# A change to a kernel

A Trainium2 kernel in Tile. Each change is traced through the code before it is run; then its result is given, and at the end why.

## The inputs

From the reference program:

~~~python
D_MODEL = 1024
BATCH = 1
SEQ = 1024
DEPTH = 1
HEAD_DIM = 64
DIFF_HEADS = 4
DIFF_WIDTH = DIFF_HEADS * 2 * HEAD_DIM
NSA_HEADS = 8
NSA_KV_HEADS = 2
NSA_GROUP = NSA_HEADS // NSA_KV_HEADS
NSA_WIDTH = NSA_HEADS * HEAD_DIM
NSA_KV_WIDTH = NSA_KV_HEADS * HEAD_DIM
CMP_BLOCK = 32
CMP_STRIDE = 16
CMP_HIDDEN = 128
SEL_BLOCK = 64
SEL_TOPN = 16
WINDOW = 512
N_GATES = 3 * NSA_HEADS
Q_BLOCK = 128
SEL_Q_BLOCK = 32
MIX_WIDTH = DIFF_WIDTH + NSA_WIDTH
D_FF = -(-8 * D_MODEL // (3 * 256)) * 256
N_ALIBI = DIFF_HEADS + NSA_HEADS
LN_EPS = 1e-5
RMS_EPS = 1e-5
NEG_INF = -1e30
DEEPNORM_ALPHA = (2.0 * DEPTH) ** 0.25
DEEPNORM_BETA = (8.0 * DEPTH) ** -0.25
OFF_DQ = 0
OFF_DK = OFF_DQ + DIFF_WIDTH
OFF_DV = OFF_DK + DIFF_WIDTH
OFF_NQ = OFF_DV + DIFF_WIDTH
OFF_CK = OFF_NQ + NSA_WIDTH
OFF_CV = OFF_CK + NSA_KV_WIDTH
OFF_SK = OFF_CV + NSA_KV_WIDTH
OFF_SV = OFF_SK + NSA_KV_WIDTH
OFF_WK = OFF_SV + NSA_KV_WIDTH
OFF_WV = OFF_WK + NSA_KV_WIDTH
N_IN = OFF_G + N_GATES
~~~

The reference program's inputs, by name, type and shape:

~~~text
x: float32 [1, 1024, 1024]
w_in: float32 [1, 1024, 2840]
diff_lq1: float32 [1, 64]
diff_lk1: float32 [1, 64]
diff_lq2: float32 [1, 64]
diff_lk2: float32 [1, 64]
diff_subln_g: float32 [1, 128]
cmp_pe_k: float32 [1, 32, 64]
cmp_w1_k: float32 [1, 2048, 128]
cmp_w2_k: float32 [1, 128, 64]
cmp_pe_v: float32 [1, 32, 64]
cmp_w1_v: float32 [1, 2048, 128]
cmp_w2_v: float32 [1, 128, 64]
w_out: float32 [1, 1024, 1024]
ln1_g: float32 [1, 1024]
ln1_b: float32 [1, 1024]
w_gate: float32 [1, 1024, 2816]
w_up: float32 [1, 1024, 2816]
w_down: float32 [1, 2816, 1024]
ln2_g: float32 [1, 1024]
ln2_b: float32 [1, 1024]
~~~

## The kernel

This version passes the check below. Parts that the changes do not touch are left out, as marked.

~~~python
import math
from contextlib import ExitStack
import numpy as np
import concourse.bass as bass
import concourse.tile as tile
from concourse import mybir
from concourse.masks import make_identity
from concourse._compat import with_exitstack
F32 = mybir.dt.float32
F32R = mybir.dt.float32r
AF = mybir.ActivationFunctionType
ALU = mybir.AluOpType
AX = mybir.AxisListType
P = 128
T = 1024
DM = 1024
NB = T // P
KT = DM // P
DFF = 2816
NF = DFF // P
NCMP = 63
WIN_BLOCKS = 5
AHEAD = 1.25
BACK_LATER = 60
FILL_LATER = 2000
BIG = 1.0e30
ALPHA = float(np.float32(2.0 ** 0.25))
LAM_INIT = 0.8 - 0.6 * math.exp(-0.3 * 0)
SLOPES = [float(v) for v in (2.0 ** (-8.0 * (np.arange(12) + 1) / 12)).astype(np.float32)]
EPS = 1e-5
@with_exitstack
def layer_kernel(ctx: ExitStack, tc: tile.TileContext, xT, x, w_t, w_vg, w_dv, lam_in, subln,
                 pe, w1, w2, w_out, ln1, w_gate, w_up, w_down, ln2, out):
    nc = tc.nc
    const = ctx.enter_context(tc.tile_pool(name="const", bufs=1))
    big = ctx.enter_context(tc.tile_pool(name="big", bufs=8))
    slots = ctx.enter_context(tc.tile_pool(name="slots", bufs=1))
    psum = ctx.enter_context(tc.tile_pool(name="psum", bufs=1, space=bass.MemoryType.PSUM))
    dram = ctx.enter_context(tc.tile_pool(name="dram", bufs=1, space=bass.MemoryType.DRAM))
    def ps_s():
        return psum.tile([P, 512], F32, tag="S", name="psS", bufs=2)
    def ps_t():
        return psum.tile([P, 512], F32, tag="T", name="psT", bufs=3)
    def ps_o():
        return psum.tile([P, 512], F32, tag="O", name="psO", bufs=1)
    def ps_m():
        return psum.tile([P, 512], F32, tag="M", name="psM", bufs=2)
    def slot(n, dt=F32R):
        return slots.tile([P, 1024], dt, tag=f"slot{n}", name=f"slot{n}", bufs=1)
    def w_tile(dt=F32R):
        return slots.tile([P, 1024], dt, tag="w", name="w", bufs=5)
    mix_d = dram.tile([NB, P, KT, P], F32, name="mix_d")
    wo_d = dram.tile([2, 4, P, 1024], F32, name="wo_d")
    x1_d = dram.tile([NB, P, DM], F32, name="x1_d")
    a_d = dram.tile([NF // 2, 7, P, 512], F32, name="a_d")
    t_d = dram.tile([NF // 2, 7, P, 512], F32, name="t_d")
    def split(src, hi, lo, l_eng="dve"):
        nc.scalar.copy(hi, src)
        eng = nc.vector if l_eng == "dve" else nc.gpsimd
        eng.tensor_sub(lo, src, hi.bitcast(F32))
    def load_split(src, hi, lo, n=1024, l_eng="dve", land=None, pieces=1):
        raw = land or w_tile(F32)
        for k in range(pieces):
            cs = slice(k * n // pieces, (k + 1) * n // pieces)
            nc.sync.dma_start(raw[:, cs], src[:, cs])
            split(raw[:, cs], hi[:, cs], lo[:, cs], l_eng)
        return hi, lo
    def load_split_here(src, hi, lo, l_eng="dve", order=(0,)):
        n = 1024 // len(order)
        for k in order:
            raw = lo[:, k * n:(k + 1) * n].bitcast(F32)
            nc.sync.dma_start(raw, src[:, k * n:(k + 1) * n])
            split(raw, hi[:, k * n:(k + 1) * n], lo[:, k * n:(k + 1) * n], l_eng)
        return hi, lo
    def w_tiles():
        lo = w_tile()
        return w_tile(), lo
    def big_tile(dt=F32R):
        return big.tile([P, 2, 1024], dt, tag="big", name="big")
    def big_tiles():
        t = big_tile()
        return [t[:, 0, :], t[:, 1, :]]
    def mm3(acc, ah, al, bh, bl, first, last, more=False):
        nc.tensor.matmul(acc, lhsT=ah, rhs=bh, start=first, stop=False, skip_group_check=more)
        nc.tensor.matmul(acc, lhsT=ah, rhs=bl, start=False, stop=False, skip_group_check=more)
        nc.tensor.matmul(acc, lhsT=al, rhs=bh, start=False, stop=last, skip_group_check=more)
    ident = const.tile([P, P], F32, name="ident")
    make_identity(nc, ident)
    mhalf = const.tile([P, 8], F32, name="mhalf")
    nc.gpsimd.memset(mhalf, -0.5)
    def rsqrt(dst, src, mul):
        n = src.shape[-1]
        nc.gpsimd.tensor_scalar(dst, src, mul, EPS, op0=ALU.mult, op1=ALU.add)
        nc.gpsimd.tensor_tensor(dst, dst, mhalf[:, :n], op=ALU.pow)
    xs = {}
    def load_x(hf, kp, pieces=1):
        xs[hf, kp] = load_split(xT[hf, kp], *big_tiles(), land=slot((0, 1, 6, 7)[kp], F32), pieces=pieces)
    def x_at(k, t0, n):
        hf, c = divmod(t0, 512)
        c += (k % 2) * 512
        return [v[:, c:c + n] for v in xs[hf, k // 2]]
    with ExitStack() as ctx_a:
        pa = ctx_a.enter_context(tc.tile_pool(name="pa", bufs=1))
        def small(shape, tag, bufs, dt=F32):
            return pa.tile(shape, dt, tag=tag, name=tag, bufs=bufs)
        def proj_rows(parts, n, i, ps):
            for wh, wl, k0, nk in parts:
                for kk in range(nk):
                    k = k0 + kk
                    mm3(ps[:, :n], *x_at(k, i * P, P), wh[:, kk * n:(kk + 1) * n], wl[:, kk * n:(kk + 1) * n],
                        k == 0, k == KT - 1)
                    yield 0.33
        def move(dst, src):
            nc.sync.dma_start(dst.bitcast(F32), src.bitcast(F32))
        def evac_k(out):
            def f(hf, ps):
                cs = slice(hf * 512, (hf + 1) * 512)
                for g in range(2):
                    own = slice(g * 64, g * 64 + 64)
                    other = slice(64 - g * 64, 128 - g * 64)
                    nc.scalar.copy(out[g][own, cs], ps[own])
                    nc.vector.tensor_sub(out[g][other, cs], ps[own], out[g][own, cs].bitcast(F32))
            return f
        def evac_q(q, scale, ps):
            nc.scalar.activation(q[0][:, 0:512], ps, AF.Copy, scale=scale)
            nc.vector.scalar_tensor_tensor(q[0][:, 512:1024], ps, scale, q[0][:, 0:512].bitcast(F32),
                                           op0=ALU.mult, op1=ALU.subtract)
            move(q[1][0:64, :], q[0][64:128, :])
            move(q[1][64:128, :], q[0][64:128, :])
            move(q[0][64:128, :], q[0][0:64, :])
        w2s = const.tile([P, 2, 64], F32, name="w2s")
        pes = const.tile([P, 2, 16], F32, name="pes")
        kcc = [const.tile([P, 64], F32R, name=f"kcc{g}") for g in range(2)]
        vcc = [const.tile([P, P], F32R, name=f"vcc{g}") for g in range(2)]
# ... lines 135 to 180 left out
        def evac_c(A):
            def f(hf, ps):
                for g in range(2):
                    src = ps[g * 64:g * 64 + 64]
                    c0 = hf * 512
                    nc.scalar.copy(A[g][0:64, c0:c0 + 512], src)
                    if hf == 0:
                        nc.vector.tensor_copy(A[g][64:128, 0:511], src[:, 1:512])
                    else:
                        nc.vector.tensor_copy(A[g][64:128, 511:1023], src)
            return f
        dsel = pa.tile([P, 1024], F32, tag="dsel", name="dsel", bufs=1)
        dwin = pa.tile([P, 640], F32, tag="dwin", name="dwin", bufs=1)
        qscale = pa.tile([P, 12], F32, tag="qscale", name="qscale", bufs=1)
        valid = pa.tile([P, 8], F32, tag="valid", name="valid", bufs=1)
        lam = pa.tile([P, 4], F32, tag="lam", name="lam", bufs=1)
        g08 = pa.tile([P, 1], F32, tag="g08", name="g08", bufs=1)
        gates = pa.tile([P, 8, 24], F32, tag="gates", name="gates", bufs=1)
        def masks():
# ... lines 200 to 223 left out
            nc.vector.tensor_sub(lam[:, 0:1], lam[:, 3:4], lam[:, 2:3])
            nc.vector.tensor_scalar(lam[:, 0:1], lam[:, 0:1], -LAM_INIT, None, op0=ALU.add)
            nc.sync.dma_start(g08, subln)
            nc.vector.tensor_scalar(g08, g08, 1.0 - LAM_INIT, None, op0=ALU.mult)
        def q_of(qt, i, a):
            q = qt[1 + i // 4][a]
            c = (i % 4) * P
            return q[:, c:c + P], q[:, 512 + c:512 + c + P]
        def scores(q, k, k0, width, dist, slope, m, t):
            n = (width + 511) // 512
            w = width // n
            for h in range(n):
                ps = ps_s()
                ks = slice(k0 + h * w, k0 + (h + 1) * w)
                nc.tensor.matmul(ps[:, :w], lhsT=q[0], rhs=k[:, ks], start=True, stop=False)
                nc.tensor.matmul(ps[:, :w], lhsT=q[1], rhs=k[:, ks], start=False, stop=True)
                if h == 0 and n == 2:
                    m0 = pa.tile([P, 1], F32, tag="m0", name="m0", bufs=4)
                nc.vector.tensor_tensor_reduce(out=t[:, h * w:(h + 1) * w], in0=ps[:, :w],
                                               in1=dist[:, h * w:(h + 1) * w], scale=slope,
                                               scalar=3.0e38 if h == 0 else m0, op0=ALU.add, op1=ALU.min,
                                               accum_out=m if h == n - 1 else m0)
        def t_tiles(width):
            if width <= 512:
                t = pa.tile([P, 1024], F32, tag="t", name="t", bufs=6)
                return [t[:, 0:512], t[:, 512:1024]]
            return [pa.tile([P, 1024], F32, tag="t", name="t", bufs=6) for _ in range(2)]
        def exps(t, width, m, r):
            nc.scalar.activation(t[:, :width], t[:, :width], AF.Exp, bias=m, scale=-1.0, accum_out=r)
        def pt_tile():
            return pa.tile([P, 1024], F32R, tag="pt", name="pt", bufs=3)
        def transposed(srcs, rows=P):
            tp = ps_t()
            for n, s in enumerate(srcs):
                nc.tensor.transpose(tp[:rows, n * P:(n + 1) * P], s, ident)
            w = len(srcs) * P
            pt = pt_tile().rearrange("p (h n) -> p h n", h=2)
            if rows == P:
                split(tp[:, :w], pt[:, 0, :w], pt[:, 1, :w])
            else:
                nc.scalar.copy(pt[0:rows, 0, :w], tp[0:rows, :w])
                nc.vector.tensor_sub(pt[rows:2 * rows, 0, :w], tp[0:rows, :w], pt[0:rows, 0, :w].bitcast(F32))
            return pt
        def nsa_units(p, qt, K, V):
            g = p // 2
# ... lines 269 to 271 left out
            def cmp_front(hf):
                pc = pa.tile([P, 2, 4, 64], F32, tag="pc", name="pc", bufs=2)
                ps = ps_s()
                for a in range(2):
                    for i4 in range(4):
                        q = q_of(qt, hf * 4 + i4, a)
                        o = ps[:, (a * 4 + i4) * 64:(a * 4 + i4 + 1) * 64]
                        nc.tensor.matmul(o, lhsT=q[0], rhs=kcc[g], start=True, stop=False)
                        nc.tensor.matmul(o, lhsT=q[1], rhs=kcc[g], start=False, stop=True)
                st = small([P, 3, 2, 4], "cst", 2)
                nc.scalar.copy(pc.rearrange("p a i n -> p (a i n)"), ps)
                nc.gpsimd.affine_select(pc, pc, pattern=[[0, 2], [P, 4], [-16, 64]], base=hf * 512 - 31,
                                        channel_multiplier=1, compare_op=ALU.is_ge, fill=BIG)
# ... lines 285 to 340 left out
        def diff_units(h, qt, kd, V):
            slope = SLOPES[h]
            state = {}
            def make(i):
                hf, i4 = divmod(i, 4)
                width = (i + 1) * P
                ts = []
                def front():
                    m = small([P, 2], "m", 4)
                    if i4 == 0:
                        state["r0", hf] = small([P, 4], "r0", 2)
                    r0, r1 = state["r0", hf][:, i4:i4 + 1], small([P, 1], "r1", 4)
                    ts.extend(t_tiles(width))
                    for c in range(2):
                        scores(q_of(qt, i, c), kd[c], 0, width, dsel[:, 1024 - width:], slope, m[:, c:c + 1], ts[c])
                        exps(ts[c], width, m[:, c:c + 1], r1 if c else r0)
                    nc.vector.reciprocal(r1, r1)
                    nc.vector.scalar_tensor_tensor(r1, r0, lam[:, 0:1], r1, op0=ALU.mult, op1=ALU.mult)
                    cut = width * 5 // 8
                    nc.vector.scalar_tensor_tensor(ts[0][:, :cut], ts[1][:, :cut], r1, ts[0][:, :cut],
                                                   op0=ALU.mult, op1=ALU.add)
                    nc.gpsimd.tensor_scalar(ts[1][:, cut:width], ts[1][:, cut:width], r1, None, op0=ALU.mult)
                    nc.gpsimd.tensor_add(ts[0][:, cut:width], ts[0][:, cut:width], ts[1][:, cut:width])
                def back(fill):
                    if i4 == 0:
                        state["orow"] = small([P, 4, P], "od", 2)
                        state["ss"] = small([P, 4], "ss", 2)
                    orow, ss = state["orow"], state["ss"]
                    po = ps_o()
                    for j4 in range(0, i + 1, 4):
                        js = range(j4, min(j4 + 4, i + 1))
                        pt = transposed([ts[0][:, j * P:(j + 1) * P] for j in js])
                        for n, j in enumerate(js):
                            v = V[j // 2][:, (j % 2) * 512 + (h % 2) * 256:(j % 2) * 512 + (h % 2 + 1) * 256]
                            nc.tensor.matmul(po[:, :256], lhsT=pt[:, 0, n * P:(n + 1) * P], rhs=v,
                                             start=(j == 0), stop=False)
                            nc.tensor.matmul(po[:, :256], lhsT=pt[:, 1, n * P:(n + 1) * P], rhs=v,
                                             start=False, stop=(j == i))
                        fill((j4 + len(js)) / (i + 1))
                    tmp = small([P, P], "ms", 2)
                    nc.scalar.copy(tmp, po[:, 128:256])
                    nc.vector.tensor_add(orow[:, i4, :], po[:, 0:128], tmp)
                    nc.scalar.activation(tmp, orow[:, i4, :], AF.Square, accum_out=ss[:, i4:i4 + 1])
                    if i4 == 3:
                        late.append(lambda: finish(orow, ss, state["r0", hf]))
                def finish(orow, ss, r0):
                    nc.vector.tensor_mul(r0, r0, r0)
                    nc.vector.tensor_scalar(r0, r0, EPS, None, op0=ALU.mult)
                    nc.vector.scalar_tensor_tensor(ss, ss, 1.0 / P, r0, op0=ALU.mult, op1=ALU.add)
                    nc.gpsimd.tensor_tensor(ss, ss, mhalf[:, :4], op=ALU.pow)
                    nc.vector.tensor_mul(orow, orow, ss.unsqueeze(2).to_broadcast([P, 4, P]))
                    tp = ps_t()
                    for n in range(4):
                        nc.tensor.transpose(tp[:, n * P:(n + 1) * P], orow[:, n, :], ident)
                    for n in range(2):
                        md = small([P, 256], "tmp", 3)
                        nc.scalar.activation(md, tp[:, n * 256:(n + 1) * 256], AF.Copy, scale=g08)
                        b = hf * 4 + n * 2
                        nc.sync.dma_start(mix_d[b:b + 2, :, h, :].rearrange("i p t -> p i t"),
                                          md.rearrange("p (i t) -> p i t", t=P))
                return front, back, 2.0 * (i + 1) + 1
            return [make(i) for i in range(NB)]
        def proj_steps(w, hf, done):
            ps = ps_m()
            for k in range(KT):
                ks = slice(k * P, (k + 1) * P)
                mm3(ps, w[0][:, ks], w[1][:, ks], *x_at(k, hf * 512, 512), k == 0, k == KT - 1)
                yield 0.65
            done(hf, ps)
        def k_fill(n, where, out, halves=(0, 1)):
            def steps():
                if 0 in halves:
                    out.extend([slot(m) for m in where])
                    out.append(load_split(w_t[n], *w_tiles(), l_eng="pool", pieces=2))
                for hf in halves:
                    yield from proj_steps(out[2], hf, evac_k(out))
            return steps, 5.2 * len(halves)
        def q_tile():
            return pa.tile([P, 1024], F32R, tag="q", name="q", bufs=4)
        def q_fill(n, hf, qt, tiles=w_tiles):
            def steps():
                if hf == 0:
                    qt.append(load_split(w_t[n], *tiles(), l_eng="pool", pieces=2))
                w = qt[0]
                def done(_, ps):
                    q = [q_tile() for _ in range(2)]
                    evac_q(q, qscale[:, n - 4:n - 3], ps)
                    qt.append(q)
                yield from proj_steps(w, hf, done)
            return steps, 5.2
        def dv_fill(pair, where, out, blocks):
            def steps():
                parts = [(*load_split(w_dv[pair, :, kk, :], *w_tiles(), l_eng="pool", pieces=2), 4 * kk, 4) for kk in range(2)]
                for i in blocks:
                    if i % 2 == 0:
                        out.append(slot(where[i // 2]))
                    ps = ps_m()
                    yield from proj_rows(parts, 256, i, ps)
                    dst = out[i // 2][:, (i % 2) * 512:(i % 2 + 1) * 512].rearrange("p (h s e) -> p h s e", h=2, s=2)
                    split(ps[:, :256].rearrange("p (h e) -> p h e", h=2), dst[:, :, 0, :], dst[:, :, 1, :])
            return steps, 2.61 * len(blocks)
        acc, wo, lnp = [None] * NB, {}, []
        def wo_copy(nh):
            def steps():
                for kp in range(KT // 2):
                    nc.sync.dma_start(wo_d[nh, kp], w_out[nh, kp])
                    yield 0.0
            return steps, 0.0
        def wo_fill(nh):
            def steps():
                for kp in range(KT // 2):
                    wo[nh, kp] = load_split_here(wo_d[nh, kp], *big_tiles(), l_eng="pool", order=(0, 1))
                yield 0.0
            return steps, 0.0
        mix_rows = {}
        def out_start(i):
            acc[i] = slot((8, 9, 10, 11, 4, 2, 3, 5)[i], F32)
            nc.sync.dma_start(acc[i], x[i * P:(i + 1) * P, :])
            mix_rows[i] = load_split_here(mix_d[i].rearrange("p k t -> p (k t)"), *w_tiles(),
                                           "dve" if i < 4 else "pool", order=(1, 0))
        def out_half(i, nh, ps):
            m = mix_rows[i]
            cs = slice(nh * 512, (nh + 1) * 512)
            for k in (4, 5, 6, 7, 0, 1, 2, 3):
                ks = slice(k * P, (k + 1) * P)
                ws = slice((k % 2) * 512, (k % 2 + 1) * 512)
                w = wo[nh, k // 2]
                mm3(ps, m[0][:, ks], m[1][:, ks], w[0][:, ws], w[1][:, ws], k == 4, k == 3)
                yield 0.65
            nc.vector.scalar_tensor_tensor(acc[i][:, cs], acc[i][:, cs], ALPHA, ps, op0=ALU.mult, op1=ALU.add)
        def norm1(i, **kw):
            layer_norm(acc[i], **kw)
            nc.sync.dma_start(x1_d[i], acc[i])
        def out_fill(i, normed):
            def steps():
                out_start(i)
                for nh in range(2):
                    yield from out_half(i, nh, ps_m())
                if normed:
                    norm1(i)
            return steps, 10.4
        def norm_params(src):
            lnp[:] = [slot(0, F32), slot(1, F32)]
            for n in range(2):
                nc.sync.dma_start(lnp[n], src[n].unsqueeze(0).to_broadcast([P, DM]))
        def layer_norm(y, store=None, vector_only=False, st=None):
            if st is None:
                st = norm_stats(y, None, 1)
            norm_stats(y, st, 0)
            mv = const.tile([P, 4], F32, tag="mv", name="mv", bufs=2)
            nc.vector.bn_aggr(mv[:, 0:2], st)
            rsqrt(mv[:, 2:3], mv[:, 1:2], 1.0)
            if vector_only:
                for hf in range(2):
                    cs = slice(hf * 512, (hf + 1) * 512)
                    nc.vector.scalar_tensor_tensor(y[:, cs], y[:, cs], mv[:, 0:1], lnp[0][:, cs],
                                                   op0=ALU.subtract, op1=ALU.mult)
                    nc.vector.scalar_tensor_tensor(y[:, cs], y[:, cs], mv[:, 2:3], lnp[1][:, cs],
                                                   op0=ALU.mult, op1=ALU.add)
                    if store is not None:
                        nc.sync.dma_start(store[:, cs], y[:, cs])
                return
            nc.vector.tensor_scalar(mv[:, 3:4], mv[:, 0:1], mv[:, 2:3], -1.0, op0=ALU.mult, op1=ALU.mult)
            nc.scalar.activation(y, y, AF.Identity, bias=mv[:, 3:4], scale=mv[:, 2:3])
            nc.gpsimd.tensor_mul(y, y, lnp[0])
            nc.vector.tensor_add(y, y, lnp[1])
            if store is not None:
                nc.sync.dma_start(store, y)
        def norm_stats(y, st, hf):
            if st is None:
                st = const.tile([P, 2, 6], F32, tag="st", name="st", bufs=4)
            nc.vector.bn_stats(st[:, hf, :], y[:, hf * 512:(hf + 1) * 512])
            return st
        def ln_fill(rows):
            def steps():
                norm_params(ln1)
                for i in rows:
                    norm1(i)
                yield 0.0
            return steps, 0.0
        def t_tile(dt=F32R):
            return pa.tile([P, 1024], dt, tag="t", name="t", bufs=6)
# ... lines 523 to 534 left out
        w3.append(load_split(w_t[2], t_tile(), t_tile(), land=slot(9, F32), l_eng="pool", pieces=2))
# ... lines 536 to 542 left out
        A = [[t_tile(F32) for _ in range(2)] for _ in range(2)]
        K = [[slot(0), slot(1)], []]
# ... lines 545 to 556 left out
        vd = [[], []]
        first_q = q_fill(4, 0, qn[0], lambda: [q_tile(), q_tile()])[0]()
        next(first_q)
        parts = []
# ... lines 561 to 568 left out
        V = [[slot(n) for n in sl] for sl in ((2, 3), (4, 5))]
        for i in range(NB):
            if i == 3:
                for c in range(2):
                    compress_out(c, gelu[c])
            ps = ps_t()
            for _ in proj_rows(parts, 280, i, ps):
                pass
            for n in range(4):
                kind, g = divmod(n, 2)
                dst = V[kind][g][:, i * P:(i + 1) * P]
                split(ps[:, n * 64:(n + 1) * 64], dst[:, 0:64], dst[:, 64:128])
            nc.scalar.activation(gates[:, i, :], ps[:, 256:280], AF.Exp, scale=-1.0)
        nc.vector.tensor_scalar(gates, gates, 1.0, None, op0=ALU.add)
        nc.vector.reciprocal(gates, gates)
        for h in range(8):
            nc.vector.tensor_mul(gates[:, :, 3 * h], gates[:, :, 3 * h], valid)
        def nsa(p):
            return lambda: nsa_units(p, qn[p], K[p // 2], [V[0][p // 2], V[1][p // 2]])
        made = {}
        def diff(h, first=0, last=NB):
            def f():
                if h not in made:
                    made[h] = diff_units(h, qd[h], kd[h], vd[h // 2])
                return made[h][first:last]
            return f
        def qf(p, hf):
            return q_fill(4 + p, hf, qn[p])
        def kf(hf):
            return k_fill(3, (6, 7), K[1], (hf,))
        def qdf(h, hf, tiles=w_tiles):
            return q_fill(8 + 2 * h, hf, qd[h], tiles)
        def kdf(h, hf):
            return k_fill(9 + 2 * h, ((0, 1), (2, 4))[h % 2], kd[h], (hf,))
        def dvf(pair, blocks):
            return dv_fill(pair, ((8, 9, 10, 11), (6, 7, 3, 5))[pair], vd[pair], blocks)
        held = []
        def finish_held():
            while held:
                held.pop(0)()
        def held_fill():
            def steps():
                tc.cur_priority -= FILL_LATER
                finish_held()
                tc.cur_priority += FILL_LATER
                yield 0.0
            return steps, 0.0
        phases = [
            (nsa(0), [qf(0, 1), kf(0), qf(1, 0), kf(1)], 1, 0, 1),
            (nsa(1), [qf(1, 1), dvf(0, range(8)), wo_copy(0), qf(2, 0)], 1, 0, 1),
            (nsa(2), [qf(2, 1), kdf(0, 0), wo_copy(1), qf(3, 0), kdf(0, 1)], 1, 0, 1),
            (nsa(3), [qf(3, 1), kdf(1, 0), qdf(0, 0), kdf(1, 1)], 1, 0, 1),
            (diff(0), [qdf(0, 1), dvf(1, range(4)), qdf(1, 0)], 1, 0, 1),
            (diff(1), [qdf(1, 1), dvf(1, range(4, 8)), kdf(2, 0), kdf(2, 1), qdf(2, 0)], 1, 0, 1),
            (diff(2, 0, 4), [kdf(3, 0), kdf(3, 1), qdf(3, 0)], 0, 0, 2),
            (diff(3, 0, 4), [qdf(2, 1)], 0, 0, 2),
            (diff(2, 4), [wo_fill(0), qdf(3, 1), wo_fill(1), held_fill(), out_fill(0, False), out_fill(1, False)], 0, 0, 2),
            (diff(3, 4), [ln_fill((0, 1)), out_fill(2, True), out_fill(3, True)], 0, 0, 2),
        ]
        pending = []
        def finish_unit(pump):
            held.extend(late)
            late.clear()
            if pending:
                back, base, size = pending.pop(0)
                tc.cur_priority += BACK_LATER
                back(lambda part: pump and pump(base + part * size))
                tc.cur_priority -= BACK_LATER
            finish_held()
        for make, fillers, due, after, look in phases:
            units = make()
            total = sum(u[2] for u in units[:-1])
            due_cost = sum(f[1] for f in fillers[:due])
            rate = sum(f[1] for f in fillers) / total if after == 0 else sum(f[1] for f in fillers[due:]) / (total - after)
            queue = [f[0] for f in fillers]
            run = {"gen": None, "spent": 0.0, "closed": 0}
            def pump(at, first=0):
                if after:
                    goal = due_cost * min(1.0, at / after) + max(0.0, at - after) * rate
                else:
                    goal = at * rate * AHEAD
                while run["spent"] < goal or run["closed"] < first:
                    if run["gen"] is None:
                        if not queue:
                            return
                        run["gen"] = queue.pop(0)()
                    tc.cur_priority += FILL_LATER
                    c = next(run["gen"], None)
                    tc.cur_priority -= FILL_LATER
                    if c is None:
# ... lines 659 to 675 left out
    pb = ctx.enter_context(tc.tile_pool(name="pb", bufs=1, reuse_waits="tile"))
    LO, HI = slice(0, 512), slice(512, 1024)
    def x_tile(name):
        return [pb.tile([P, 4, 512], F32R, tag=name, name=name)]
    def x_big():
        return [big_tile().rearrange("p a (b n) -> p (a b) n", n=512)]
    def x_slots(n):
        return [w_tile().rearrange("p (k n) -> p k n", n=512) for _ in range(n)]
    X = {n: (x_tile(f"x{n}h"), x_tile(f"x{n}l")) for n in ("11", "21")}
    def x_put(name, i, rows):
        tp = ps_t()
        for k in range(4):
            nc.tensor.transpose(tp[:, k * P:(k + 1) * P], rows[:, k * P:(k + 1) * P], ident)
        src = tp.rearrange("p (k t) -> p k t", t=P)
        h, l = X[name]
        n = 4 // len(h)
        cs = slice((i % 4) * P, (i % 4 + 1) * P)
        for j in range(len(h)):
            split(src[:, j * n:(j + 1) * n], h[j][:, :, cs], l[j][:, :, cs])
    def half_tile(n):
        return pb.tile([P, 512], F32, tag=f"half{n}", name=f"half{n}")
    def x_sums(i):
        b11, b21 = acc[i - 4][:, LO], acc[i - 4][:, HI]
        b12, b22 = acc[i][:, LO], acc[i][:, HI]
        t3, t2 = half_tile(2 * (i % 2)), half_tile(2 * (i % 2) + 1)
        nc.vector.tensor_sub(b11, b12, b11)
        nc.vector.tensor_sub(t3, b22, b12)
        x_put("T3", i, t3)
        nc.vector.tensor_sub(t2, b22, b11)
        x_put("T2", i, t2)
        nc.gpsimd.tensor_sub(b21, b21, t2)
    def out_half_now(i, nh, ps):
        for _ in out_half(i, nh, ps):
            pass
    for i in (4, 5):
        out_start(i)
    for i in range(4):
        x_put("11", i, acc[i][:, LO])
        x_put("21", i, acc[i][:, HI])
        if i == 2:
            for nh in range(2):
                out_half_now(4, nh, ps_s())
            norm1(4)
    for n in ("T3", "T2"):
        X[n] = (x_tile(f"x{n}h"), x_tile(f"x{n}l"))
    for nh in range(2):
        out_half_now(5, nh, ps_m())
    x_sums(4)
    norm1(5)
    for i in (6, 7):
        out_start(i)
        out_half_now(i, 0, ps_s())
    x_sums(5)
    X["22"] = (x_big(), x_big())
    out_half_now(6, 1, ps_m())
    norm1(6)
    for i in (4, 5):
        x_put("22", i, acc[i][:, HI])
    out_half_now(7, 1, ps_m())
    x_sums(6)
    norm1(7, vector_only=True)
    x_put("22", 6, acc[6][:, HI])
    turns = {"banks": 0, "gate": 0}
    def banks():
        turns["banks"] += 1
        return [ps_s(), ps_s(), ps_m(), ps_m()] if turns["banks"] % 2 else [ps_o(), ps_t(), ps_t(), ps_t()]
    def product(bank, op, name, more=False):
        for k in range(4):
            n = 4 // len(X[name][0])
            bh, bl = (t[k // n][:, k % n, :] for t in X[name])
            ks = slice(k * P, (k + 1) * P)
            mm3(bank, op[0][:, ks], op[1][:, ks], bh, bl, not more and k == 0, k == 3, more)
    def one_op(n, src):
        t = slot(n)
        split(src, t[:, LO], t[:, HI])
        return t[:, LO], t[:, HI]
    def two_ops(raw):
        t = big_tiles()
        split(raw, *t)
        return [[v[:, part] for v in t] for part in (LO, HI)]
    def gate_up(u, w, f, sa):
        raw1, raw2 = slot((6, 7)[u % 2], F32), slot(0, F32) if u % 2 else w_tile(F32)
        nc.sync.dma_start(raw1, w[f])
        nc.sync.dma_start(raw2, w[f + 1])
        a11, a12, a21, a22 = raw1[:, LO], raw1[:, HI], raw2[:, LO], raw2[:, HI]
        c11, c12, c21, u_ = banks()
        places = (5, 10, 9) if u == 1 else (4, 2, 3)
        o11, o12 = two_ops(raw1)
        product(c11, o11, "11")
        nc.scalar.copy(sa, c11)
        product(c11, o12, "21", True)
        yield c11
        sb, sc = half_tile(2), half_tile(3)
        nc.vector.tensor_sub(a21, a11, a21)
        o3 = one_op(places[0], a21)
        yield
        nc.vector.tensor_sub(a21, a22, a21)
        nc.vector.tensor_add(a11, a21, a11)
        nc.vector.tensor_sub(a12, a12, a21)
        o1, o4 = two_ops(raw1)
        o2 = one_op(places[1], a21)
        o22 = one_op(places[2], a22)
        product(c21, o3, "T3")
        nc.scalar.copy(sb, c21)
        product(c12, o1, "T1")
        nc.scalar.copy(sc, c12)
        nc.gpsimd.tensor_add(sb, sb, sc)
        product(c12, o4, "22", True)
        product(u_, o2, "T2")
        nc.vector.tensor_add(sa, u_, sa)
        nc.gpsimd.tensor_add(sb, sb, sa)
        nc.vector.tensor_add(sc, c12, sa)
        product(c21, o22, "T4", True)
        nc.vector.tensor_add(sa, c21, sa)
        yield (c11, sc), (sa, sb)
    def gate_tile():
        turns["gate"] += 1
        return slot((1, 8, 5)[(turns["gate"] - 1) % 3], F32)
    def down_weights(p):
        f1, f2 = slot(11, F32), slot(9, F32)
        nc.sync.dma_start(f1, w_down[2 * p])
        nc.sync.dma_start(f2, w_down[2 * p + 1])
        for n, t in ((0, f1[:, LO]), (1, f2[:, LO]), (2, f2[:, HI])):
            nc.sync.dma_start(t_d[p, n], t)
        nc.vector.tensor_sub(f1[:, HI], f2[:, HI], f1[:, HI])
        nc.vector.tensor_add(f1[:, LO], f1[:, HI], f1[:, LO])
        nc.vector.tensor_sub(f2[:, HI], f2[:, HI], f1[:, LO])
        nc.vector.tensor_sub(f2[:, LO], f2[:, LO], f1[:, LO])
        for n, t in ((1, f2[:, HI]), (2, f1[:, LO]), (3, f1[:, HI]), (4, f2[:, LO])):
            nc.sync.dma_start(t_d[p, 2 + n], t)
    def hidden_operands(p, g):
        a11, a21, a12, a22 = g[0][:, LO], g[0][:, HI], g[1][:, LO], g[1][:, HI]
        q0, q1 = slot(10, F32), slot(11, F32)
        nc.sync.dma_start(a_d[p, 0], a11)
        nc.sync.dma_start(a_d[p, 1], a12)
        nc.sync.dma_start(a_d[p, 2], a22)
        nc.vector.tensor_sub(a21, a11, a21)
        nc.vector.tensor_sub(q0[:, LO], a22, a21)
        nc.vector.tensor_add(q0[:, HI], q0[:, LO], a11)
        nc.vector.tensor_sub(q1[:, LO], a12, q0[:, LO])
        for n, t in ((3, a21), (2, q0[:, LO]), (1, q0[:, HI]), (4, q1[:, LO])):
            nc.sync.dma_start(a_d[p, 2 + n], t)
    for p in range(NF // 2):
        f = 2 * p
        g = [gate_tile() for _ in range(2)]
        gate, up = gate_up(f, w_gate, f, half_tile(0)), gate_up(f + 1, w_up, f, half_tile(1))
        next(gate)
        if p == 0:
            x_sums(7)
            X["T1"] = (x_big(), x_big())
            next(up)
        next(gate)
        if p == 0:
            for i in range(4, 8):
                x_put("T1", i, acc[i - 4][:, LO])
            x_put("22", 7, acc[7][:, HI])
            X["T4"] = (x_slots(2), x_slots(2))
            for i in range(4):
                x_put("T4", i, acc[i][:, HI])
        for t, cs in zip(g, next(gate)):
            for c, part in zip(cs, (LO, HI)):
                nc.scalar.activation(t[:, part], c, AF.Silu)
        if p > 0:
            next(up)
            down_weights(p - 1)
        next(up)
        cu = next(up)
        for n in range(2):
            for c, part in zip(cu[n], (LO, HI)):
                eng = nc.vector if (n, part) == (0, LO) else nc.gpsimd
                eng.tensor_mul(g[n][:, part], c, g[n][:, part])
        hidden_operands(p, g)
    down_weights(NF // 2 - 1)
    A_AT = {1: 0, 2: 1, 4: 2, 5: 3, 6: 4, 7: 5, 3: 6}
    B_AT = {1: 0, 2: 1, 3: 2, 5: 3, 6: 4, 7: 5, 4: 6}
    n_step = [0]
    X_TAGS = ["x11h", "x11l", "x21h", "x21l", "xT3h", "xT3l", "xT2h", "xT2l"]
    PLACES = X_TAGS[:6] + ["big"] * 4 + X_TAGS[6:] + ["big"] * 4
    def place():
        n_step[0] += 1
        return PLACES[(n_step[0] - 1) % len(PLACES)]
    def down_operand(n, p, where):
        op = big_tile() if where == "big" else pb.tile([P, 2, 1024], F32R, tag=where, name="op")
        raw = op[:, 1, :].bitcast(F32)
        nc.sync.dma_start(raw[:, LO], a_d[p, A_AT[n]])
        nc.sync.dma_start(raw[:, HI], t_d[p, B_AT[n]])
        split(raw, op[:, 0, :], op[:, 1, :])
        return op
    def mm_down(bank, op, j, first, last, more):
        js = slice(j * P, (j + 1) * P)
        mm3(bank, op[:, 0, js], op[:, 1, js], op[:, 0, HI], op[:, 1, HI], first, last, more)
    NP = NF // 2
    def down(n, bs, more=False):
        for p in range(NP):
            op = down_operand(n, p, place())
            for j in range(4):
                mm_down(bs[j], op, j, not more and p == 0, p == NP - 1, more)
    def halves(*n):
        return [t[:, part] for t in [slot(k, F32) for k in n] for part in (LO, HI)]
    def residual(i, t):
        acc[i] = t
        nc.sync.dma_start(t, x1_d[i])
    def add_to(i, part, src):
        dst = acc[i][:, part]
        nc.vector.scalar_tensor_tensor(dst, dst, ALPHA, src, op0=ALU.mult, op1=ALU.add)
    us, ws = halves(5, 9), halves(10, 11)
    bs = banks()
    down(1, bs)
    for j in range(4):
        nc.scalar.copy(us[j], bs[j])
        residual(j, slot((2, 4, 3, 6)[j], F32))
    down(2, bs, True)
    for j in range(4):
        add_to(j, LO, bs[j])
    bs = banks()
    down(6, bs)
    for j in range(4):
        nc.vector.tensor_add(us[j], bs[j], us[j])
        residual(j + 4, w_tile(F32))
    norm_params(ln2)
    bs = banks()
    down(5, bs)
    for j in range(4):
        nc.vector.tensor_add(ws[j], bs[j], us[j])
    down(3, bs, True)
    for j in range(4):
        add_to(j, HI, bs[j])
        nc.gpsimd.tensor_add(acc[j][:, HI], acc[j][:, HI], us[j])
        layer_norm(acc[j], out[j * P:(j + 1) * P, :])
    bs = banks()
    ops = []
    for p in range(NP):
        op = down_operand(7, p, X_TAGS[p % 8])
        for j in range(4):
            mm_down(bs[j], op, j, p == 0, p == NP - 1, False)
        ops.append(down_operand(4, p, "big" if p < 8 else X_TAGS[p - 5]))
    st = []
    for j in range(4):
        add_to(j + 4, HI, bs[j])
        nc.vector.tensor_add(acc[j + 4][:, HI], acc[j + 4][:, HI], ws[j])
        add_to(j + 4, LO, bs[j])
        nc.vector.tensor_add(acc[j + 4][:, LO], acc[j + 4][:, LO], us[j])
        st.append(norm_stats(acc[j + 4], None, 1))
    bs = banks()
    for j in range(4):
        for p, op in enumerate(ops):
            mm_down(bs[j], op, j, p == 0, p == NP - 1, False)
        dst = acc[j + 4][:, LO]
        nc.vector.tensor_add(dst, dst, bs[j])
        layer_norm(acc[j + 4], out[(j + 4) * P:(j + 5) * P, :], vector_only=True, st=st[j])
def _cols(w, start, n):
    return w[:, start:start + n].reshape(KT, P, n).transpose(1, 0, 2)
def _layout(inputs):
# ... lines 929 to 931 left out
    OFF_DQ, OFF_DK, OFF_DV, OFF_NQ = 0, 512, 1024, 1536
    OFF_CK, OFF_CV, OFF_SK, OFF_SV, OFF_WK, OFF_WV, OFF_G = 2048, 2176, 2304, 2432, 2560, 2688, 2816
# ... lines 934 to 941 left out
    w_dv = np.stack([_cols(w, OFF_DV + 256 * n, 256).reshape(P, 2, 1024) for n in range(2)])
# ... lines 943 to 946 left out
    tiles = lambda m: m.reshape(KT, P, NF, P).transpose(2, 1, 0, 3).reshape(NF, P, KT * P)
# ... lines 948 to 965 left out
def kernel(**inputs):
# ... lines 967 to 970 left out
    for name, a in _layout(inputs).items():
        a = np.ascontiguousarray(a)
        arrays[f"in_{name}_dram"] = a
        args.append(nc.dram_tensor(f"in_{name}_dram", a.shape, mybir.dt.from_np(a.dtype), kind="ExternalInput").ap())
    args.append(nc.dram_tensor("out_0_dram", (T, DM), F32, kind="ExternalOutput").ap())
# ... lines 976 to 980 left out
~~~

## The check

Each version is built for the chip and then run in the instruction-level simulator with its race detector on. The run must end, and the outputs must be finite and agree with the reference within bounds. A version can fail by a data race, a semaphore race, a deadlock, NaN or inf, wrong values, a read of memory that it has not written, or a refusal by the build. The simulator fills memory that was never written with NaN and refuses most reads of bytes that still belong to an earlier tile. Tile gives a tile its slot at its first write; tiles of one tag take their slots in the order in which the code first writes them, while other ready work may be reordered; a deadlock over slots is found when the kernel is built.

## Change 1, to the kernel above

~~~diff
--- before.py
+++ after.py
@@ -250,8 +250,16 @@
             return [pa.tile([P, 1024], F32, tag="t", name="t", bufs=6) for _ in range(2)]
         def exps(t, width, m, r):
             nc.scalar.activation(t[:, :width], t[:, :width], AF.Exp, bias=m, scale=-1.0, accum_out=r)
-        def pt_tile():
-            return pa.tile([P, 1024], F32R, tag="pt", name="pt", bufs=3)
+        def pt_tile(dt=F32R):
+            return pa.tile([P, 1024], dt, tag="pt", name="pt", bufs=3)
+        def transposed_whole(srcs):
+            tp = ps_t()
+            for n, s in enumerate(srcs):
+                nc.tensor.transpose(tp[:, n * P:(n + 1) * P], s, ident)
+            w = len(srcs) * P
+            pt = pt_tile(F32)
+            nc.scalar.copy(pt[:, :w], tp[:, :w])
+            return pt
         def transposed(srcs, rows=P):
             tp = ps_t()
             for n, s in enumerate(srcs):
@@ -369,18 +377,15 @@
                     po = ps_o()
                     for j4 in range(0, i + 1, 4):
                         js = range(j4, min(j4 + 4, i + 1))
-                        pt = transposed([ts[0][:, j * P:(j + 1) * P] for j in js])
+                        pt = transposed_whole([ts[0][:, j * P:(j + 1) * P] for j in js])
                         for n, j in enumerate(js):
-                            v = V[j // 2][:, (j % 2) * 512 + (h % 2) * 256:(j % 2) * 512 + (h % 2 + 1) * 256]
-                            nc.tensor.matmul(po[:, :256], lhsT=pt[:, 0, n * P:(n + 1) * P], rhs=v,
-                                             start=(j == 0), stop=False)
-                            nc.tensor.matmul(po[:, :256], lhsT=pt[:, 1, n * P:(n + 1) * P], rhs=v,
-                                             start=False, stop=(j == i))
+                            c = (j % 4) * 256 + (h % 2) * P
+                            nc.tensor.matmul(po[:, :P], lhsT=pt[:, n * P:(n + 1) * P], rhs=V[j // 4][:, c:c + P],
+                                             start=(j == 0), stop=(j == i))
                         fill((j4 + len(js)) / (i + 1))
                     tmp = small([P, P], "ms", 2)
-                    nc.scalar.copy(tmp, po[:, 128:256])
-                    nc.vector.tensor_add(orow[:, i4, :], po[:, 0:128], tmp)
-                    nc.scalar.activation(tmp, orow[:, i4, :], AF.Square, accum_out=ss[:, i4:i4 + 1])
+                    nc.vector.tensor_copy(orow[:, i4, :], po[:, :P])
+                    nc.scalar.activation(tmp, po[:, :P], AF.Square, accum_out=ss[:, i4:i4 + 1])
                     if i4 == 3:
                         late.append(lambda: finish(orow, ss, state["r0", hf]))
                 def finish(orow, ss, r0):
@@ -428,16 +433,19 @@
                     qt.append(q)
                 yield from proj_steps(w, hf, done)
             return steps, 5.2
-        def dv_fill(pair, where, out, blocks):
+        dv_parts = {}
+        def dv_fill(pair, where, out, blocks, tiles):
             def steps():
-                parts = [(*load_split(w_dv[pair, :, kk, :], *w_tiles(), l_eng="pool", pieces=2), 4 * kk, 4) for kk in range(2)]
+                if pair not in dv_parts:
+                    dv_parts[pair] = [(*load_split(w_dv[pair, :, kk, :], *tiles(kk), l_eng="pool", pieces=2), 4 * kk, 4)
+                                      for kk in range(2)]
+                parts = dv_parts[pair]
                 for i in blocks:
-                    if i % 2 == 0:
-                        out.append(slot(where[i // 2]))
+                    if i % 4 == 0:
+                        out.append(slot(where[i // 4], F32))
                     ps = ps_m()
                     yield from proj_rows(parts, 256, i, ps)
-                    dst = out[i // 2][:, (i % 2) * 512:(i % 2 + 1) * 512].rearrange("p (h s e) -> p h s e", h=2, s=2)
-                    split(ps[:, :256].rearrange("p (h e) -> p h e", h=2), dst[:, :, 0, :], dst[:, :, 1, :])
+                    nc.scalar.copy(out[i // 4][:, (i % 4) * 256:(i % 4 + 1) * 256], ps[:, :256])
             return steps, 2.61 * len(blocks)
         acc, wo, lnp = [None] * NB, {}, []
         def wo_copy(nh):
@@ -479,8 +487,10 @@
                 if normed:
                     norm1(i)
             return steps, 10.4
-        def norm_params(src):
+        def norm_params(src, after=None):
             lnp[:] = [slot(0, F32), slot(1, F32)]
+            if after is not None:
+                not_before(after, *lnp)
             for n in range(2):
                 nc.sync.dma_start(lnp[n], src[n].unsqueeze(0).to_broadcast([P, DM]))
         def layer_norm(y, store=None, vector_only=False, st=None):
@@ -601,7 +611,8 @@
         def kdf(h, hf):
             return k_fill(9 + 2 * h, ((0, 1), (2, 4))[h % 2], kd[h], (hf,))
         def dvf(pair, blocks):
-            return dv_fill(pair, ((8, 9, 10, 11), (6, 7, 3, 5))[pair], vd[pair], blocks)
+            tiles = [lambda kk: w_tiles(), lambda kk: [slot(n) for n in ((10, 11), (3, 5))[kk]]][pair]
+            return dv_fill(pair, ((8, 9), (6, 7))[pair], vd[pair], blocks, tiles)
         held = []
         def finish_held():
             while held:
@@ -619,9 +630,9 @@
             (nsa(2), [qf(2, 1), kdf(0, 0), wo_copy(1), qf(3, 0), kdf(0, 1)], 1, 0, 1),
             (nsa(3), [qf(3, 1), kdf(1, 0), qdf(0, 0), kdf(1, 1)], 1, 0, 1),
             (diff(0), [qdf(0, 1), dvf(1, range(4)), qdf(1, 0)], 1, 0, 1),
-            (diff(1), [qdf(1, 1), dvf(1, range(4, 8)), kdf(2, 0), kdf(2, 1), qdf(2, 0)], 1, 0, 1),
+            (diff(1), [qdf(1, 1), kdf(2, 0), kdf(2, 1), qdf(2, 0)], 1, 0, 1),
             (diff(2, 0, 4), [kdf(3, 0), kdf(3, 1), qdf(3, 0)], 0, 0, 2),
-            (diff(3, 0, 4), [qdf(2, 1)], 0, 0, 2),
+            (diff(3, 0, 4), [qdf(2, 1), dvf(1, range(4, 8))], 0, 0, 2),
             (diff(2, 4), [wo_fill(0), qdf(3, 1), wo_fill(1), held_fill(), out_fill(0, False), out_fill(1, False)], 0, 0, 2),
             (diff(3, 4), [ln_fill((0, 1)), out_fill(2, True), out_fill(3, True)], 0, 0, 2),
         ]
@@ -724,17 +735,17 @@
     norm1(5)
     for i in (6, 7):
         out_start(i)
-        out_half_now(i, 0, ps_s())
+    for nh in range(2):
+        out_half_now(6, nh, ps_s())
     x_sums(5)
-    X["22"] = (x_big(), x_big())
-    out_half_now(6, 1, ps_m())
     norm1(6)
-    for i in (4, 5):
-        x_put("22", i, acc[i][:, HI])
-    out_half_now(7, 1, ps_m())
+    for nh in range(2):
+        out_half_now(7, nh, ps_m())
     x_sums(6)
     norm1(7, vector_only=True)
-    x_put("22", 6, acc[6][:, HI])
+    X["22"] = (x_big(), x_big())
+    for i in (4, 5, 6):
+        x_put("22", i, acc[i][:, HI])
     turns = {"banks": 0, "gate": 0}
     def banks():
         turns["banks"] += 1
@@ -821,9 +832,9 @@
         gate, up = gate_up(f, w_gate, f, half_tile(0)), gate_up(f + 1, w_up, f, half_tile(1))
         next(gate)
         if p == 0:
+            next(up)
             x_sums(7)
             X["T1"] = (x_big(), x_big())
-            next(up)
         next(gate)
         if p == 0:
             for i in range(4, 8):
@@ -837,7 +848,9 @@
                 nc.scalar.activation(t[:, part], c, AF.Silu)
         if p > 0:
             next(up)
-            down_weights(p - 1)
+            if p == 2:
+                down_weights(0)
+            down_weights(p)
         next(up)
         cu = next(up)
         for n in range(2):
@@ -845,7 +858,6 @@
                 eng = nc.vector if (n, part) == (0, LO) else nc.gpsimd
                 eng.tensor_mul(g[n][:, part], c, g[n][:, part])
         hidden_operands(p, g)
-    down_weights(NF // 2 - 1)
     A_AT = {1: 0, 2: 1, 4: 2, 5: 3, 6: 4, 7: 5, 3: 6}
     B_AT = {1: 0, 2: 1, 3: 2, 5: 3, 6: 4, 7: 5, 4: 6}
     n_step = [0]
@@ -872,8 +884,12 @@
                 mm_down(bs[j], op, j, not more and p == 0, p == NP - 1, more)
     def halves(*n):
         return [t[:, part] for t in [slot(k, F32) for k in n] for part in (LO, HI)]
-    def residual(i, t):
+    def not_before(src, *tiles):
+        for t in tiles:
+            nc.vector.tensor_copy(t[:, 0:1], src[:, 0:1])
+    def residual(i, t, after):
         acc[i] = t
+        not_before(after, t)
         nc.sync.dma_start(t, x1_d[i])
     def add_to(i, part, src):
         dst = acc[i][:, part]
@@ -883,7 +899,7 @@
     down(1, bs)
     for j in range(4):
         nc.scalar.copy(us[j], bs[j])
-        residual(j, slot((2, 4, 3, 6)[j], F32))
+        residual(j, slot((2, 4, 3, 6)[j], F32), us[j])
     down(2, bs, True)
     for j in range(4):
         add_to(j, LO, bs[j])
@@ -891,8 +907,8 @@
     down(6, bs)
     for j in range(4):
         nc.vector.tensor_add(us[j], bs[j], us[j])
-        residual(j + 4, w_tile(F32))
-    norm_params(ln2)
+        residual(j + 4, w_tile(F32), us[j])
+    norm_params(ln2, us[3])
     bs = banks()
     down(5, bs)
     for j in range(4):
~~~

### Trace

1. Hunks in order.
- `pt_tile(dt)` and `transposed_whole`: tag "pt", PSUM tag "T", F32 instead of a hi/lo pair.
- `back`: one F32 matmul per block into `po[:, :P]`; `V[j // 4]`; the Square now reads `po`.
- `dv_fill`: cache `dv_parts`, a `tiles` argument, F32 output slots, four blocks per slot.
- `norm_params(src, after)`.
- `dvf`: values in (8, 9) and (6, 7); pair 1 weights in slots 10, 11, 3, 5.
- `phases`: `dvf(1, range(4, 8))` moves from `diff(1)` to `diff(3, 0, 4)`.
- Rows 6 and 7 and the "22" operand are reordered.
- First `next(up)` now precedes `x_sums(7)`.
- `down_weights` runs at another trip, with pair 0 at p = 2.
- `not_before` writes one column before the residual and ln2 loads.

2. Is the F32 product legal? `lhsT=pt[...]` is F32 from `pt_tile(F32)`, and `rhs=V[j // 4]` is F32 from `slot(where[i // 4], F32)`. Both are SBUF operands, and the output is 128 columns of one bank. Each slice is 128 by 128. The Trainium skill's tensor page gives FP32 accumulation and a 512-column limit. Both operands have one dtype, so no mixed form appears.

3. Do columns match? `w_dv` gives 256 columns per k, which is two heads of 128. Block i goes to `(i % 4) * 256`, and the reader takes `(j % 4) * 256 + (h % 2) * P`. For j = 0 that is slot 0, columns 0 or 128. For j = 5, h = 3 it is slot 1, column 384. For j = 7, h = 3 it is column 896, ending at 1024. Writer and reader agree.

4. Partial transposes: unit i = 4 has j4 = 4 with one block. `transposed_whole` writes `pt[:, :128]` and the matmul reads only n = 0. `start=(j == 0)` and `stop=(j == i)` bracket the group: i = 0 has both on one matmul, i = 7 has start at 0 and stop at 7. No other group opens in `po`'s bank. No unwritten column is read.

5. `nc.vector.tensor_copy(orow..., po[:, :P])` and the ScalarE Square read one bank. The PSUM page says two engines reading one bank at once collide. These are two accesses of one tile, whose same-bank accesses from two engines are serialised by the framework. The Square's sum equals the former one, since `orow` is now `po` itself.

6. Pair 1 weights: `dvf(1, range(4))` first writes slots 10, 11, 3 and 5 in `diff(0)`. Could `nsa(3)` still need slots 3 and 5 (`V[0][1]`, `V[1][1]`)? Diff unit sizes are 3, 5, ..., 17, and the first seven sum to 63. Fillers cost 5.2 + 10.44 + 5.2 = 20.84, so goal = at × 0.331 × 1.25. `qdf(0, 1)` runs first and costs 5.2, so dv starts near at = 12.6, inside the third unit or later. `pending` from `nsa(3)` with look 1 is popped well before that. The exact driver loop is left out and is not guessed at.

7. Does anything take 10, 11, 3 or 5 before the second dv call? `kdf` uses (0, 1) and (2, 4), values use 8, 9, 6 and 7, and `out_start(0)`, `(1)` take 8 and 9 in `diff(2, 4)`. `acc[2]`, `acc[3]` take 10 and 11 in `diff(3, 4)`; `acc[6]`, `acc[7]` take 3 and 5 after the phases. The cached parts therefore survive to `diff(3, 0, 4)`.

8. Is x alive for the late call? Blocks 4 to 7 read `xs[1, *]`. `wo_fill(0)` is a filler of the next phase, and `qdf(3, 1)` after it also reads half 1. The dv call precedes it. Who needs slot 7 first? The back of `diff(2)` unit 4, in the phase after the filler. In `diff(3, 0, 4)` every j is below 4, so `V[0]` suffices. Leftover fillers are handled in unprinted lines; `qdf(2, 1)` in the same queue is likewise needed by that next phase.

9. Tag "w", 5 buffers. Pair 1 now takes only a raw w tile per kk. In `diff(2, 0, 4)`, `qd[2]` weights hold 2, `kdf(3)` holds 2 plus raw 1: exactly 5. `qdf(3, 0)` then takes what `kdf(3)` freed. Moving dv adds no w tile there, because its weights are cached.

10. Tag "q", 4 buffers. `diff(1)` fillers now sum to 20.8. `qdf(2, 0)` ends near at = 50, past units 0 to 3 (cumulative 24), so the first-half q tiles have had their fronts issued. `qdf(1, 1)` ends near 12.6 and takes `qd[0]`'s second half, whose fronts are in the previous phase.

11. Rows 6 and 7: both `out_start` calls need 4 w tiles. Rows 4 and 5 were consumed by `out_half_now` earlier, so slots free. `x_sums(6)` follows `norm1(6)`, and `x_sums(5)` follows `norm1(5)`. `x_sums` alters `acc[i - 4]` only, so the later `x_put("22", i, acc[i][:, HI])` sees normalised rows. "22" is written after every `wo` reader, so two of the 8 big buffers come free.

12. Early `next(up)`: does it collide over half tiles? Its first stage writes `half_tile(1)`, a two_ops tile, slots 7 and 0, and `c11` in tag "O", then yields before `sb, sc = half_tile(2), half_tile(3)`. `x_sums(7)` uses halves 2 and 3, written before those. Slot 0 held `lnp[0]`, last read by `norm1(7)`. X "11" and "21" are complete for rows 0 to 3. `x_put` takes tag "T", of which `up` has written none. Up's second stage writes slot 5 (`acc[7]`) only after `x_put("22", 7, ...)`. Big tiles: "22" 2, "T1" 2, operands 2, within 8.

13. `down_weights`: p = 1 does pair 1, p = 2 does 0 then 2, p = 3 does 3, p = 10 does 10. All 11 are written once. Slots 11 and 9: only u = 1 puts an operand in slot 9, during p = 0; q1 of `hidden_operands(p)` comes after f1's stores in code. For p = 2 the second f1 waits on the first's readers. `t_d` is read by `down` only after the loop, through tracked tiles.

14. `not_before`: is `us[j]` written before its column is copied? Yes: `nc.scalar.copy(us[j], bs[j])` or the `tensor_add` precedes it. The DMA then overwrites all 1024 columns, a write-after-write on one tile, so the column's temporary value disappears. `norm_params` calls a name assigned later in the same function, but only `norm_params(ln2, us[3])` reaches it, after the definition. The VectorE write waits for old holders of slots 2, 4, 3, 6, 0, 1 and w, all of whose readers come earlier in code, so no cycle forms.

15. Weighing: no step ended in a fault. The riskiest new access is the read of cached dv weights in slots 10, 11, 3 and 5 across several phases; the table `(8, 9, 10, 11, 4, 2, 3, 5)[i]` with its later `out_fill` calls closes it. Residual doubt lies in the unprinted filler driver. The forecast is a pass.

Verdict before the run: it passes the check (chance of passing: 86 in 100).

### Result

The version passed the check. It also gave the right result on a Trainium2 chip.

## Why change 1 passed

A near version deadlocked:

~~~text
DeadlockException: Deadlock detected!
Tile slot6_8251 (needed by I-8253, InstDMACopy from kernel.py::764) is waiting for a slot of tag 'slot6' (without tag= or offset=, a tile's tag is its name) of pool 'slots' (bufs=1); all of that tag's slots are held by slot6_5500.
Tile slot2_7818 (needed by I-7819, InstDMACopy from kernel.py::462) is waiting for a slot of tag 'slot2' (without tag= or offset=, a tile's tag is its name) of pool 'slots' (bufs=1); all of that tag's slots are held by slot2_6462.
[cut]
~~~

From that version to this one:

~~~diff
--- before.py
+++ after.py
@@ -434,7 +434,11 @@
                 yield from proj_steps(w, hf, done)
             return steps, 5.2
-        def dv_fill(pair, where, out, blocks):
+        dv_parts = {}
+        def dv_fill(pair, where, out, blocks, tiles):
             def steps():
-                parts = [(*load_split(w_dv[pair, :, kk, :], *w_tiles(), l_eng="pool", pieces=2), 4 * kk, 4) for kk in range(2)]
+                if pair not in dv_parts:
+                    dv_parts[pair] = [(*load_split(w_dv[pair, :, kk, :], *tiles(kk), l_eng="pool", pieces=2), 4 * kk, 4)
+                                      for kk in range(2)]
+                parts = dv_parts[pair]
                 for i in blocks:
                     if i % 4 == 0:
@@ -608,5 +612,6 @@
             return k_fill(9 + 2 * h, ((0, 1), (2, 4))[h % 2], kd[h], (hf,))
         def dvf(pair, blocks):
-            return dv_fill(pair, ((8, 9), (6, 7))[pair], vd[pair], blocks)
+            tiles = [lambda kk: w_tiles(), lambda kk: [slot(n) for n in ((10, 11), (3, 5))[kk]]][pair]
+            return dv_fill(pair, ((8, 9), (6, 7))[pair], vd[pair], blocks, tiles)
         held = []
         def finish_held():
~~~

The riskiest place is tag "w" (`bufs=5`) once `dvf(1, range(4, 8))` sits in `diff(3, 0, 4)`. By then `qdf(3, 0)` has loaded two w tiles that stay live until `qdf(3, 1)` in the next phase.

The near version called `load_split(..., *w_tiles(), ...)` again inside the second dv call. That needs four operand tiles besides the two held ones, six before any raw tile, against five slots. The held pair is released only by matmuls of `qdf(3, 1)`. Their `ps_m()` banks come later in tag order than the banks of the waiting dv blocks, so the wait closes on itself.

Two lines prevent it. `if pair not in dv_parts` skips the reload, and `[slot(n) for n in ((10, 11), (3, 5))[kk]]` keeps pair 1's weights outside tag "w". Nothing first writes those four slots again before the second dv call.

The printed message names slot6 and slot2, wanted by `raw1` in `gate_up` and by `out_start`. These are likely later waits behind the w cycle; no printed line of the message names tag "w", so the cycle is read from the code and the diff. In the earlier passing kernel the reload followed `qdf(1, 1)`, the last reader of `qd[1]`'s weights, so all five slots could be had. The deciding rule: one tag's tiles take slots in the order in which the code first writes them, each held until its last use, here its last reader.

The trace in hindsight. The forecast was right. Steps 7 and 9 decided it: slots 10, 11, 3 and 5 keep the weights until the late call, and the cached parts add no w tile. Step 9 stopped short of the count that rules out a reload through tag "w": two tiles held for `qdf(3, 1)` plus four for a reload exceed five. Steps 6 and 8 rested partly on the driver lines left out, and step 10's timing too; the pass settles that their slot orders close on the built schedule. It also agrees with step 2 on the F32 operands and with step 12 on the earlier `next(up)`.

To carry over. When a filler that loads weights moves to a later phase, count the tag's live tiles at the new place, including weights kept for a filler that comes later, and check that cached weights sit in slots nobody rewrites before the last call.
